# A change to a kernel

A Trainium2 kernel in raw Bass. Each change is traced through the code before it is run; then its result is given, and at the end why.

## The inputs

From the reference program:

~~~python
D_MODEL = 2048
BATCH = 1
SEQ = 256
DEPTH = 1
N_HEADS_MLA = 8
Q_LORA = 512
KV_LORA = 256
MLA_NOPE = 128
MLA_ROPE = 64
MLA_V = 128
MLA_QK = MLA_NOPE + MLA_ROPE
DIL_GROUPS = ((128, 1), (512, 4), (2048, 16))
N_DIL_GROUPS = len(DIL_GROUPS)
N_HEADS_DIL = 8
DIL_HEAD = 128
DIL_ROT = DIL_HEAD // 4
ROPE_THETA = 500000.0
D_FF = 5632
PLE_DIM = 256
EPS = 1e-6
Q_BLOCK = 128
NEG = -1e30
OFF_CQ = 0
OFF_CKV = OFF_CQ + Q_LORA
OFF_KR = OFF_CKV + KV_LORA
OFF_DIL = OFF_KR + MLA_ROPE
DIL_QKV = N_DIL_GROUPS * 3 * N_HEADS_DIL * DIL_HEAD
OFF_GATE = OFF_DIL + DIL_QKV
N_BRANCH = 2
D_IN = OFF_GATE + N_BRANCH * D_MODEL
kernel_name = "hybrid_mla_dilated_gated_macaron"
_drawn_inputs = setup_inputs
def setup_inputs(seed: int = 0) -> dict:
    key = jax.random.key(seed)
    ks = jax.random.split(key, 32)
    f32 = jnp.float32
    def nrm(k, shape, fan):
        return jax.random.normal(k, shape, f32) * fan ** -0.5
    def gain(k, shape):
        return 1.0 + 0.1 * jax.random.normal(k, shape, f32)
    Dp = DEPTH
    return {
        "x": jax.random.normal(ks[0], (BATCH, SEQ, D_MODEL), f32),
        "p": jax.random.normal(ks[1], (DEPTH, BATCH, SEQ, PLE_DIM), f32),
        "positions": jnp.arange(SEQ, dtype=jnp.int32)[None, :]
        + jax.random.randint(ks[2], (BATCH, 1), 0, 4096, dtype=jnp.int32),
        "g_ffn1": gain(ks[3], (Dp, D_MODEL)),
        "w1_gate": nrm(ks[4], (Dp, D_MODEL, D_FF), D_MODEL),
        "w1_up": nrm(ks[5], (Dp, D_MODEL, D_FF), D_MODEL),
        "w1_down": nrm(ks[6], (Dp, D_FF, D_MODEL), D_FF),
        "g_mix": gain(ks[7], (Dp, D_MODEL)),
        "w_in": nrm(ks[8], (Dp, D_MODEL, D_IN), D_MODEL),
        "g_cq": gain(ks[9], (Dp, Q_LORA)),
        "w_uq": nrm(ks[10], (Dp, Q_LORA, N_HEADS_MLA * MLA_QK), Q_LORA),
        "g_ckv": gain(ks[11], (Dp, KV_LORA)),
        "w_ukv": nrm(ks[12], (Dp, KV_LORA, N_HEADS_MLA * (MLA_NOPE + MLA_V)), KV_LORA),
        "g_q_mla": gain(ks[13], (Dp, MLA_QK)),
        "g_k_mla": gain(ks[14], (Dp, MLA_QK)),
        "g_q_dil": gain(ks[15], (Dp, N_DIL_GROUPS, DIL_HEAD)),
        "g_k_dil": gain(ks[16], (Dp, N_DIL_GROUPS, DIL_HEAD)),
        "w_br_mla": nrm(ks[17], (Dp, N_HEADS_MLA * MLA_V, D_MODEL), N_HEADS_MLA * MLA_V),
        "w_br_dil": nrm(ks[18], (Dp, N_HEADS_DIL * DIL_HEAD, D_MODEL), N_HEADS_DIL * DIL_HEAD),
        "w_o": nrm(ks[19], (Dp, D_MODEL, D_MODEL), D_MODEL),
        "g_ffn2": gain(ks[20], (Dp, D_MODEL)),
        "w2_gate": nrm(ks[21], (Dp, D_MODEL, D_FF), D_MODEL),
        "w2_up": nrm(ks[22], (Dp, D_MODEL, D_FF), D_MODEL),
        "w2_down": nrm(ks[23], (Dp, D_FF, D_MODEL), D_FF),
        "g_ple": gain(ks[24], (Dp, D_MODEL)),
        "w_ple_gate": nrm(ks[25], (Dp, D_MODEL, D_MODEL), D_MODEL),
        "w_ple_proj": nrm(ks[26], (Dp, PLE_DIM, D_MODEL), PLE_DIM),
    }
def setup_inputs(seed=0):
    import zlib
    import numpy as np
    out = dict(_drawn_inputs(seed))
    spreads = {}
    factors = {'g_cq': 6.361,
     'g_ckv': 4.235,
     'g_q_mla': 6.081,
     'g_k_mla': 6.695,
     'g_q_dil': 6.84,
     'g_k_dil': 7.211,
     'g_ple': 37.093,
     'g_ffn2': 3.411}
    for name, (base, spread) in spreads.items():
        noise = np.random.default_rng([zlib.crc32(name.encode()), seed]).standard_normal(out[name].shape)
        drawn = base * np.exp(spread * noise) if base else spread * noise
        out[name] = __import__('jax').numpy.asarray(drawn.astype(out[name].dtype))
    for name, factor in factors.items():
        out[name] = (out[name] * factor).astype(out[name].dtype)
    return out
~~~

## The kernel

This version passes the check below. Parts that the changes do not touch are left out, as marked.

~~~python
from contextlib import ExitStack
import concourse.bass as bass
from concourse import mybir
ALU = mybir.AluOpType
ACT = mybir.ActivationFunctionType
AX_X = mybir.AxisListType.X
F32 = mybir.dt.float32
# ... lines 8 to 13 stand in the diff
SLOTS = 4
UNIT = 1024
EPS = 1e-6
PRIMED = 1
WARM = 6
ROUND = 1.5 * 2.0 ** 23
TWO_PI_1 = 6.28125
TWO_PI_2 = 0.0019340515136718750
TWO_PI_3 = 6.283185307179586 - TWO_PI_1 - TWO_PI_2
PI_DOWN = 3.1415925
class Chain:
    def __init__(self, eng, sem):
        self.eng, self.sem, self.n, self.past = eng, sem, 0, 0
    def __call__(self, ins):
        ins.then_inc(self.sem, 1)
        self.n += 1
        self.eng.wait_ge(self.sem, self.past + self.n)
# ... lines 31 to 35 left out
def hybrid_layer(nc, out, x, p, positions, g_ffn1, w1_gate, w1_up, w1_down, g_mix, w_in, g_cq, w_uq,
# ... lines 37 to 39 left out
    _, S, D = x.shape
    FF = w1_gate.shape[2]
# ... lines 42 to 52 left out
    T, KD, KF = S // P, D // P, FF // P
# ... lines 54 to 57 left out
    FFN_TURNS, FFN_BODY = FF // BANK, 2 * KD // 2
    MERGE_TURNS, MERGE_BODY = D // BANK, 2 * (KD // 2 + H // 2)
    counts = [FFN_TURNS * FFN_BODY, 2 * KF, KD, KD, 2 * (LQ // P), 2 * (LKV // P),
              KD, 2 * GROUPS * KD, KD, MERGE_TURNS * MERGE_BODY, 2 * KD,
              FFN_TURNS * FFN_BODY, 2 * KF, 2 * (KD + PLE // P)]
# ... lines 63 to 69 left out
    assert sorted(DOWN_ORDER) == list(range(KF // 2))
    assert all(n % SLOTS == 0 for n in counts)
    with ExitStack() as ctx:
        def sem(name):
            return ctx.enter_context(nc.semaphore(name))
# ... lines 75 to 89 left out
        KB = 1024
        front = -(-nc.sbuf_base // KB) * KB
        base = front + 96 * KB
        room = nc.sbuf_top - base
        def whole(name, where, shape, dt=F32):
            return nc.alloc_sbuf_tensor_at(name, shape, dt, offset=front + where)
        res = whole("res", 0, [P, T, D])
        hT = whole("hT", 16 * KB, [P, KD, 2, S], F32R)
        hTh, hTl = hT[:, :, 0, :], hT[:, :, 1, :]
        raw = whole("raw", 48 * KB, [P, SLOTS, UNIT])
# ... lines 100 to 106 stand in the diff
            return nc.alloc_sbuf_tensor_at(name, shape, dt, offset=base + where)
        gq_mla = at("gq_mla", 101 * KB, [P, QK])
        aTh, aTl = at("aTh", 0, [P, KF, S], F32R), at("aTl", 44 * KB, [P, KF, S], F32R)
        aR = at("aR", 44 * KB, [P, KF, S])
        FH, FL = at("FH", 0, [P, 4, 3, P], F32R), at("FL", 6 * KB, [P, 4, 3, P], F32R)
        sums, ends = at("sums", 12 * KB, [P, 4, BANK]), at("ends", 20 * KB, [P, 4, BANK])
        TH, TL = at("TH", 28 * KB, [P, 4, BANK], F32R), at("TL", 36 * KB, [P, 4, BANK], F32R)
        whole_x, forms = at("whole_x", 28 * KB, [P, 3, 2, S]), at("forms", 36 * KB, [P, 4, 3, P])
        TH_d, TL_d = whole("TH_d", 16 * KB, [P, 4, BANK], F32R), whole("TL_d", 24 * KB, [P, 4, BANK], F32R)
        sums_d = whole("sums_d", 24 * KB, [P, 4, BANK])
        FH_d, FL_d, forms_d = [], [], []
        for q in range(len(DOWN_PAIRS)):
            place, where = (at, 97 * KB) if q == 0 else (whole, 32 * KB + (q - 1) * 3 * KB) if q < 6 else (at, 92 * KB)
            FH_d.append(place(f"FH_d{q}", where, [P, 3, P], F32R))
# ... lines 121 to 126 stand in the diff
        pos_i, pos_f = at("pos_i", 96 * KB + 768, [P, T], I32), at("pos_f", 96 * KB + 800, [P, T])
        q_tok, kv_tok = at("q_tok", 0, [P, T, H * QK]), at("kv_tok", 16 * KB, [P, T, H * (NOPE + HD)])
        cTh, cTl = at("cTh", 32 * KB, [P, NG, S], F32R), at("cTl", 38 * KB, [P, NG, S], F32R)
        nT = at("nT", 32 * KB, [P, H, 2, S])
        rh = at("rh", 48 * KB, [P, T, 2, H, ROPE])
        rT = at("rT", 56 * KB, [P, 2, H // 2, S])
        sq = at("sq", 56 * KB, [P, H * QK])
        tmpA, tmpB = at("tmpA", 62 * KB, [P, H, ROPE // 2]), at("tmpB", 63 * KB, [P, H, ROPE // 2])
        k_rot = at("k_rot", 96 * KB, [P, T, ROPE])
        c_tok = at("c_tok", 88 * KB, [P, T, LAT])
        prob_m, pT_m = at("prob_m", 88 * KB, [P, 2, 2 * P]), at("pT_m", 90 * KB, [P, 2 * P])
        om = at("om", 0, [P, H, 2, S], F32R)
        omh, oml = om[:, :, 0, :], om[:, :, 1, :]
        qT, kT = at("qT", 16 * KB, [P, H, GROUPS, S]), at("kT", 40 * KB, [P, H, GROUPS, S])
# ... lines 141 to 145 left out
        od = at("od", 16 * KB, [P, H, 2, S], F32R)
        odh, odl = od[:, :, 0, :], od[:, :, 1, :]
        mTh, mTl = at("mTh", 48 * KB, [P, KD, S], F32R), at("mTl", 64 * KB, [P, KD, S], F32R)
# ... lines 149 to 152 left out
        whole_m, forms_m = at("whole_m", 32 * KB, [P, 3, 2, S]), at("forms_m", 40 * KB, [P, 4, 3, P])
# ... lines 154 to 157 left out
        pTh, pTl = at("pTh", 18 * KB, [P, PLE // P, S], F32R), at("pTl", 20 * KB, [P, PLE // P, S], F32R)
        raw_in = [sem(f"raw_in{j}") for j in range(SLOTS)]
        hi_ready, lo_ready = sem("hi_ready"), sem("lo_ready")
        unit_done = sem("unit_done")
        x_first, x_in = sem("x_first"), [sem(f"x_in{j}") for j in range(4)]
        ident_in, row1_in, rows_in, consts_in, gains_in, p_in = (
            sem(n) for n in ("ident_in", "row1_in", "rows_in", "consts_in", "gains_in", "p_in"))
        ones_ready, gains_turned, gcol_ready, angles_ready, tables_ready = (
            sem(n) for n in ("ones_ready", "gains_turned", "gcol_ready", "angles_ready", "tables_ready"))
        ss_ready, var_ready, dev_ready, inv_ready = (sem(n) for n in ("ss_ready", "var_ready", "dev_ready", "inv_ready"))
        turned, tr_hi, tr_lo = sem("turned"), sem("tr_hi"), sem("tr_lo")
        sig_ready, am_ready, a_turned, a_raw, ah_ready, a_ready = (
            sem(n) for n in ("sig_ready", "am_ready", "a_turned", "a_raw", "ah_ready", "a_ready"))
# ... lines 171 to 176 stand in the diff
        uq_tok, ukv_tok, uq_tok_1, ukv_tok_1 = (sem(n) for n in ("uq_tok", "ukv_tok", "uq_tok_1", "ukv_tok_1"))
        mla_sq, mla_var, mla_dev, mla_inv, mla_scaled, q_rotated, mla_ready, mla_turned, rT_q, rT_k, nT_even, nT_odd = (
            sem(n) for n in ("mla_sq", "mla_var", "mla_dev", "mla_inv", "mla_scaled", "q_rotated", "mla_ready",
                             "mla_turned", "rT_q", "rT_k", "nT_even", "nT_odd"))
        dil_tok, dil_sq, dil_ss, dil_var, dil_dev, dil_ready, dil_turned, dil_T, dil_v = (
            sem(n) for n in ("dil_tok", "dil_sq", "dil_ss", "dil_var", "dil_dev", "dil_ready", "dil_turned",
                             "dil_T", "dil_v"))
        score_done, masked, exp_done, prob_ready, prob_turned, pT_ready, pv_done, o_hi, o_lo = (
            sem(n) for n in ("score_done", "masked", "exp_done", "prob_ready", "prob_turned", "pT_ready",
                             "pv_done", "o_hi", "o_lo"))
        gate_out, msig_ready, mprod_ready, m_sum, m_turned, mh_ready, m_ready = (
            sem(n) for n in ("gate_out", "msig_ready", "mprod_ready", "m_sum", "m_turned", "mh_ready", "m_ready"))
        m_forms_raw, m_forms_hi, m_forms_ready, m_p1_out, m_g1_free, m_ends = (
            sem(n) for n in ("m_forms_raw", "m_forms_hi", "m_forms_ready", "m_p1_out", "m_g1_free", "m_ends"))
        p_turned, p_hi, p_lo, psig_ready, psig_used, last_done, last_used, out_ready, out_done = (
            sem(n) for n in ("p_turned", "p_hi", "p_lo", "psig_ready", "psig_used", "last_done", "last_used",
                             "out_ready", "out_done"))
        dve_step = sem("dve_step")
        ssq = small[:, 0:4]
        var, dev, inv, nwt = (small[:, 4 + 2 * j:6 + 2 * j] for j in range(4))
        css, cvar, cdev, cinv, cnwt = (small[:, 12 + 4 * j:16 + 4 * j] for j in range(5))
        mss, mvar, mdev, minv, mnwt = (small[:, 32 + 32 * j:64 + 32 * j] for j in range(5))
        dss, dvar, ddev, dinv, dnwt = (small[:, 32 + 32 * j:48 + 32 * j] for j in range(5))
# ... lines 200 to 205 stand in the diff
        TURN_FASTS = len(FAST_TURNS) * len(FAST_PAIRS)
        FFN_FASTS = TURN_FASTS + 2 * len(DOWN_PAIRS)
        MERGE_PAIRS, GATES = (2, 4, 6), 2 * (KD // 2)
        FASTS = FFN_FASTS + (MERGE_TURNS - 1) * len(MERGE_PAIRS)
        def fasts(f, m, index=0):
            return f * FASTS + (m - 1) * len(FAST_PAIRS) + index
        def fast_merge(n):
            i, v = divmod(n - U_MERGE, MERGE_BODY)
            return 1 <= i < MERGE_TURNS and v < GATES and v // 2 in MERGE_PAIRS
# ... lines 215 to 217 left out
        def place_in(K, i):
            return 2 * DOWN_ORDER[i // 2] + i % 2 if K == KF else i
        def fast_down(K, i):
            return K == KF and i < K and DOWN_ORDER[i // 2] in DOWN_PAIRS
# ... lines 222 to 226 left out
        def left_blocks(K, k):
            if K == KF:
                return {39: (0,), 40: (1, 2), 41: (3,)}.get(k, ())
            return {6: (0,), 8: (1,), 10: (2,), 12: (3,)}.get(k, ())
        def free_bank(m):
            return 0 if m % 2 else 4
        items = [(h, t) for h in range(H) for t in range(T)]
        LAST = [(0, 0, BANK, 4), (0, BANK, UNIT, 5), (1, 0, BANK, 6), (1, BANK, BANK + S, 7), (1, BANK + S, UNIT, 0)]
# ... lines 235 to 238 left out
        def _(sp):
            def wide(n, j, w, k, c0, width=UNIT, waits=1):
                sp.wait_ge(lo_ready, n + waits - SLOTS)
                sp.dma_start(raw[:, j % SLOTS, 0:width], w[0, k * P:(k + 1) * P, ds(c0, width)])\
                  .then_inc(raw_in[j % SLOTS], 16)
            def square(n, j, w, k, c0, waits=1):
                if waits and not (isinstance(n, int) and n < SLOTS):
                    sp.wait_ge(lo_ready, n + waits - SLOTS)
                sp.dma_start(raw[:, j % SLOTS, :].rearrange("p (k c) -> p k c", k=2),
                             w[0, k * P:(k + 2) * P, ds(c0, BANK)].rearrange("(k p) c -> p k c", p=P))\
                  .then_inc(raw_in[j % SLOTS], 16)
            def load_x(quarter, c0=0, c1=BANK):
                landed = x_first if c1 == S else x_in[quarter]
                c0, c1 = quarter * BANK + c0, quarter * BANK + c1
                sp.dma_start(res[:, :, c0:c1], x[0, :, c0:c1].rearrange("(t p) c -> p t c", p=P))\
                  .then_inc(landed, 16)
            def load_gains():
                r0 = 0
                for g in (g_mix, g_ffn2, g_ple, g_cq, g_ckv, g_q_mla[:, 0:NOPE], g_k_mla[:, 0:NOPE]):
                    n = g.shape[1] // P
                    sp.dma_start(grow_rest[r0:r0 + n, :], g[0].rearrange("(k p) -> k p", p=P)).then_inc(rows_in, 16)
                    r0 += n
            def load_tables():
                sp.dma_start(freq[:, :], inverse_frequencies[0].partition_broadcast(P)).then_inc(consts_in, 16)
                with nc.allow_non_contiguous_dma(reason="256 positions"):
                    sp.dma_start(pos_i[:, :], positions[0].rearrange("(t p) -> p t", p=P)).then_inc(consts_in, 16)
                for dst, src in ((gq_mla, g_q_mla[0]), (gk_mla, g_k_mla[0])):
                    sp.dma_start(dst[:, :], src.partition_broadcast(P)).then_inc(gains_in, 16)
                for dst, src in ((gq_dil, g_q_dil[0]), (gk_dil, g_k_dil[0])):
                    sp.dma_start(dst[:, :, :], src.partition_broadcast(P)).then_inc(gains_in, 16)
                sp.dma_start(m_mla[:, :], mla_masks).then_inc(gains_in, 16)
                sp.dma_start(m_dil[:, :, :], dil_masks.rearrange("p (g c) -> p g c", g=GROUPS)).then_inc(gains_in, 16)
            def gate_up(u0, w_gate, w_up, f):
                for m in range(FFN_TURNS):
                    for v in range(FFN_BODY):
                        if f == 0 and m == 0 and v == 1:
                            load_x(0, S, BANK)
                        if f == 0 and m == 0 and v in (2, 3, 4):
                            load_x(v - 1)
                        if f == 0 and m == 0 and v == 4:
# ... lines 279 to 284 stand in the diff
                        square(u0 + n, v, w, 2 * p, m * BANK, 2 if before >= 0 and fast(before) and before % 2 == 0 else 1)
            def down(u0, w):
                for half in range(2):
                    for i in range(KF):
                        n, k, c0 = u0 + half * KF + i, place_in(KF, i), half * UNIT
                        waits = 2 if i % 2 == 0 and i >= SLOTS and fast_down(KF, i - SLOTS) else 1
                        if fast_down(KF, i):
                            square(n, i, w, k // 2 * 2, c0 + i % 2 * BANK, waits)
                        else:
                            wide(n, i, w, k, c0, UNIT, waits)
            def projection(u0, c0):
                for k in range(KD):
                    wide(u0 + k, k, w_in, k, c0)
            Q_COLS, K_COLS, V_COLS = (LAT + a * UNIT for a in range(3))
            load_x(0, 0, S)
# ... lines 300 to 312 left out
            with sp.Fori(0, GROUPS - 1) as g:
# ... lines 314 to 331 left out
            with sp.Fori(0, 2) as i:
# ... lines 333 to 344 left out
            for t in range(T):
                sp.wait_ge(res_ready, PRIMED + 12 + t + 1)
                sp.dma_start(out[0, t * P:(t + 1) * P, 0:UNIT], res[:, t, 0:UNIT]).then_inc(out_done, 16)
            for n, (t, c0, c1, b) in enumerate(LAST):
                sp.wait_ge(out_ready, n + 1)
                sp.dma_start(out[0, t * P:(t + 1) * P, UNIT + c0:UNIT + c1], res[:, t, UNIT + c0:UNIT + c1])\
                  .then_inc(out_done, 16)
            sp.wait_ge(out_done, (T + len(LAST)) * 16)
# ... lines 353 to 358 left out
        def _(pe):
# ... lines 360 to 384 left out
            def turn_blocks(src, b0, done):
                for c in range(BANK // P):
                    for t in range(T):
                        c0 = (c % 2) * S + t * P
                        mm = pe.transpose(ps[:, b0 + c // 2, c0:c0 + P], src[:, t, c * P:(c + 1) * P], ident[:, :])
                mm.then_inc(done, 1)
            def turn(src, pairs, b0):
                for n, p in enumerate(pairs):
                    for s in range(2):
                        for t in range(T):
                            mm = pe.transpose(ps[:, b0 + n, s * S + t * P:s * S + (t + 1) * P],
# ... lines 396 to 409 left out
            def gate_up(u0, f):
                r = 2 * f
                for j in range(KD // 2):
# ... lines 413 to 419 left out
                        n = 3 * KD + NG + 2
                        pe.transpose(ps[:, 7, 0:n], grow_rest[:, :], ident[0:n, 0:n]).then_inc(gains_turned, 1)
                    square_unit(u0 + j, j, 2 * j, hTh, hTl, 0, KD)
                pe.wait_ge(gcol_ready, 2)
                for j in range(KD // 2):
                    square_unit(u0 + KD // 2 + j, j, 2 * j, hTh, hTl, 4, KD)
                for m in range(1, FFN_TURNS):
                    if m in FAST_TURNS:
                        fast_turn(u0, f, m)
# ... lines 429 to 435 stand in the diff
                        pe.wait_ge(am_ready, T * (f * FFN_TURNS + m))
                        pe.wait_ge(ends_ready, 2 * (f + 1) * len(FAST_TURNS))
                        turn_blocks(gs, 2, a_turned)
                    square_unit(u0 + m * FFN_BODY + j, j, 2 * (j % 8), hTh, hTl, 6 - 2 * (j // 8), KD)
            def fast_turn(u0, f, m):
                u, b0, b1 = u0 + m * FFN_BODY, free_bank(m), free_bank(m + 1)
# ... lines 442 to 453 stand in the diff
                            pe.wait_ge(ups_out, f + 1)
                        else:
                            pe.wait_ge(ends_ready, 2 * (f * len(FAST_TURNS) + m - 1))
                    if p in FAST_PAIRS:
                        q = FAST_PAIRS.index(p)
                        forms = [(FH[:, a, q, :], FL[:, a, q, :]) for a in range(4)]
                        fast_pair(u + 2 * p, 2 * p, p, hTh, hTl, forms, TH, TL, q == 0, q == len(FAST_PAIRS) - 1,
                                  b0, b0 + 2, b0 + 1, b1, fasts(f, m, q))
                    else:
                        square_unit(u + 2 * p, 2 * p, 2 * p, hTh, hTl, b0, KD)
                        square_unit(u + 2 * p + 1, 2 * p + 1, 2 * p, hTh, hTl, b0 + 2, KD)
            def fast_pair(n, j, p, hi, lo, forms, sum_hi, sum_lo, first, last, b0, c12, c21, b1, count):
# ... lines 466 to 479 left out
                product(b1, block(ka, 0), weights(s, 0), first, last).then_inc(unit_done, 1)
# ... lines 481 to 483 left out
                product(b1 + 2, S3, T3, first, last)
                product(b1 + 3, S1, T1, first, last)
                pe.wait_ge(TL_ready, 2 * count + 2)
                product(b1 + 1, S2, T2, first, last)
                product(c21, block(kb, 1), T4, False, False).then_inc(fast_done, 1)
            def down(u0, hi, lo, K, r, ready, blocks, last_turn):
                chunks = 0
                for half in range(2):
                    for i in range(K):
# ... lines 493 to 498 left out
                        if half == 1 and i == 0 and K == KF:
                            pe.wait_ge(g1_out, r - 1 + 1)
                        if half == 1 and i == (39 if K == KF else 6):
                            pe.wait_ge(res_ready, PRIMED + 4 * (r - 1) + 2)
                            if K == KF:
                                pe.wait_ge(g1_out, r - 1 + 2)
                            turn(res, LEFT, 0)
                        n, b0, b1 = u0 + half * K + i, 4 * half, 4 - 4 * half
                        if not fast_down(K, i):
                            wide_unit(n, i, k, hi, lo, b0, UNIT, k + 1 if i == K - 1 else KF + 1)
                        elif i % 2 == 0:
                            p, q = k // 2, DOWN_PAIRS.index(k // 2)
                            if q == 0 and half == 0:
                                pe.wait_ge(a_raw, (r // 2 + 1) * FFN_TURNS)
# ... lines 513 to 517 left out
                            forms.append((hi[:, k, P:S], lo[:, k, P:S]))
                            fast_pair(n, i, p, hi, lo, forms, TH_d, TL_d, q == 0, q == len(DOWN_PAIRS) - 1,
                                      b0, b0 + 1, b0 + 2, b1, fasts_down(r, half, i))
            def last_a(f):
                pe.wait_ge(am_ready, (f + 1) * T * FFN_TURNS)
                pe.wait_ge(a_raw, (f + 1) * FFN_TURNS - 1)
                turn_blocks(gs, 6, a_turned)
            def last_m():
                pe.wait_ge(m_sum, MERGE_TURNS)
                turn_blocks(gs, 6, m_turned)
# ... lines 528 to 574 left out
            pe.wait_ge(sig_ready, T * FFN_TURNS)
            down(U_DOWN1, aTh, aTl, KF, 1, a_ready, 0, lambda: last_a(0))
# ... lines 577 to 600 left out
            def turn_heads(heads):
                for h in heads:
# ... lines 603 to 605 left out
                    for t in range(T):
                        mm = pe.transpose(ps[:, b, S + t * P:S + (t + 1) * P], kv_tok[:, t, c0:c0 + NOPE], ident[:, :])
# ... lines 608 to 615 left out
            for k in range(KD):
                if k == 10:
# ... lines 618 to 620 left out
                    for a in range(2):
                        for h2 in range(H // 2):
                            for t in range(T):
                                c0 = (h2 % 2) * S + t * P
# ... lines 625 to 651 left out
            def qk_pass(s, a, u0, at_last=None):
                for k in range(KD):
                    if k == KD - 1 and at_last:
                        at_last()
                    if k == 11:
                        pe.wait_ge(dil_ready, PRIMED + 2 * s)
                        for h in range(H):
                            for t in range(T):
                                c0 = (4 - 4 * a) * BANK + h * S + t * P
                                mm = pe.transpose(flat[:, c0:c0 + P], tok[:, t, h * HD:(h + 1) * HD], ident[:, :])
                        mm.then_inc(dil_turned, 1)
                    wide_unit(u0 + k, k, k, hTh, hTl, 4 * a, UNIT, KD)
# ... lines 664 to 700 left out
            for i in range(1, MERGE_TURNS):
# ... lines 702 to 706 left out
                for p in range(KD // 2):
# ... lines 708 to 716 left out
                    else:
                        square_unit(u + 2 * p, 2 * p, 2 * p, hTh, hTl, 0, KD)
                        if p == 0:
                            pe.wait_ge(m_sum, i)
                            pe.wait_ge(m_ready, PRIMED + i - 1)
                            turn_blocks(gs, 6, m_turned)
# ... lines 723 to 731 left out
            pe.wait_ge(sig_ready, 2 * T * FFN_TURNS)
            down(U_DOWN2, aTh, aTl, KF, 3, a_ready, FFN_TURNS, lambda: last_a(1))
            j = 0
            for h in range(2):
                if h:
                    pe.wait_ge(psig_ready, 2)
                for k in range(KD):
                    if h == 0:
# ... lines 740 to 742 left out
                        if k == 10:
                            pe.wait_ge(p_in, 16)
                            pe.wait_ge(tr_lo, 2 * PAIRS[3] + KD)
                            for t in range(T):
                                for c in range(PLE // P):
                                    mm = pe.transpose(ps[:, 5, c * S + t * P:c * S + (t + 1) * P],
# ... lines 749 to 772 left out
        def _(act):
# ... lines 774 to 776 left out
            act.activation(early[:, :], ones[:, 0:1], ACT.Copy)
            def split(n, j):
# ... lines 779 to 783 left out
                act.activation(wh[:, j % SLOTS, :], raw[:, j % SLOTS, :], ACT.Copy).then_inc(hi_ready, 1)
# ... lines 785 to 789 left out
            def high(dst, g0, before, pairs, b0):
                for n, p in enumerate(pairs):
                    act.wait_ge(turned, before + p + 1)
                    for s in range(2):
                        k = 2 * p + s
                        act.activation(dst[:, k, :], ps[:, b0 + n, s * S:(s + 1) * S], ACT.Copy,
# ... lines 796 to 819 left out
            def gate_up(u0, f):
                for n in range(FFN_TURNS * FFN_BODY):
                    m, v = divmod(n, FFN_BODY)
                    target = n + SLOTS
                    if fast(target) and target % 2:
                        half_split(u0 + target, target)
                        sums_high(fasts(f, target // FFN_BODY, FAST_PAIRS.index(target % FFN_BODY // 2)), sums, TH)
                    else:
                        ahead(u0 + n, n)
                    if m == 0:
                        entry(2 * f, v)
                        if f == 0 and v == KD // 2 - 2:
                            act.wait_ge(gains_turned, 2)
                            act.activation(gcol[:, KD:], ps[:, 7, 0:3 * KD + NG + 2], ACT.Copy).then_inc(gcol_ready, 1)
                        if v == 12:
                            act.wait_ge(forms_raw, f + 1)
                            act.activation(FH[:, :, :, :], forms[:, :, :, :], ACT.Copy).then_inc(forms_hi, 1)
                    if m in FAST_TURNS:
# ... lines 838 to 845 stand in the diff
                    else:
                        if v == KD // 2 - 1:
                            act.wait_ge(unit_done, u0 + n + 1)
                            act.wait_ge(inv_ready, 2 * f + 1)
                            silu(f, m, [ps[:, 6 + t if m else t, :] for t in range(T)])
                        if m == 0 and v == FFN_BODY - 1:
                            act.wait_ge(unit_done, u0 + n + 1)
                            act.activation(ends[:, 2:4, :], ps[:, 4:6, :], ACT.Copy).then_inc(ups_out, 1)
                        if m and v == 4:
                            turned_out(f, m - 1, 2)
                        if m and v in CHUNK_HIGHS:
                            chunk_high(f, CHUNK_HIGHS.index(v))
            def half_split(n, j):
                s = j % SLOTS
                act.wait_ge(raw_in[s], 16 * (n // SLOTS + 1))
                act.wait_ge(unit_done, n - (SLOTS - 1))
                act.activation(wh[:, s, BANK:UNIT], raw[:, s, BANK:UNIT], ACT.Copy).then_inc(hi_ready, 1)
            def sums_high(count, src, dst):
                for a in range(2):
                    act.wait_ge(sums_ready, 2 * count + a + 1)
                    if count and a == 0:
                        act.wait_ge(fast_done, count)
                    act.activation(dst[:, 2 * a:2 * a + 2, :], src[:, 2 * a:2 * a + 2, :], ACT.Copy).then_inc(TH_ready, 1)
            def silu(f, m, gates):
                if f + m:
# ... lines 871 to 878 stand in the diff
                act.wait_ge(a_raw, f * FFN_TURNS + i + 1)
                for count, q, p in down_forms(2 * f + 1, i):
                    act.wait_ge(a_forms_raw, count + 1)
                    act.activation(FH_d[q][:, :, :], forms_d[q][:, :, :], ACT.Copy).then_inc(a_forms_hi, 1)
                act.activation(aTh[:, 4 * i:4 * i + 4, :], aR[:, 4 * i:4 * i + 4, :], ACT.Copy).then_inc(ah_ready, 1)
            def last_a(f, k):
                if k == 2:
                    turned_out(f, FFN_TURNS - 1, 6)
                if k % 4 == 1 and k < 12:
                    chunk_high(f, EARLY_CHUNKS + k // 4)
            def turned_high(n, i, ready, dst, done):
                act.wait_ge(ready, n + 1)
                act.activation(dst[:, ds(i * 4, 4), :].rearrange("p k s -> p (k s)"), banks(6, UNIT), ACT.Copy)\
# ... lines 892 to 895 left out
            def down(u0, K, r, last_turn, meanwhile=None):
                for half in range(2):
                    for k in range(K):
                        n, target = u0 + half * K + k, k + SLOTS
# ... lines 900 to 913 left out
            def v_tile(g, b0):
                act.wait_ge(unit_done, (U_V0, U_V1, U_V2)[g] + KD)
                act.activation(vd[:, g, 0:UNIT], banks(b0, UNIT), ACT.Copy, scale=inv[:, 0:1]).then_inc(dil_v, 1)
            def square_heads(t, src, step, width):
# ... lines 918 to 923 left out
                elif t:
# ... lines 925 to 936 left out
            def attention(first, prob, pT, oh, n_keys, scale, turned_bank, out_bank, between):
                def out_high(u):
                    h, t = items[u]
                    act.wait_ge(pv_done, first + u + 1)
                    act.activation(oh[:, h, t * P:(t + 1) * P], ps[:, out_bank + u % 2, 0:P], ACT.Copy)\
                       .then_inc(o_hi, 1)
                for u, (h, t) in enumerate(items):
# ... lines 944 to 948 left out
                    act.activation(pT[:, 0:n], banks(turned_bank, n), ACT.Copy).then_inc(pT_ready, 1)
# ... lines 950 to 957 left out
            act.activation(gcol[:, 0:KD], ps[:, 2, 0:KD], ACT.Copy).then_inc(gcol_ready, 1)
# ... lines 959 to 969 left out
            down(U_DOWN1, KF, 1, lambda k: last_a(0, k), tables)
# ... lines 971 to 974 left out
            for t in range(T):
                act.activation(c_tok[:, t, :], banks(2 * t, LAT), ACT.Copy, scale=inv[:, t:t + 1]).then_inc(lat_tok, 1)
# ... lines 977 to 990 left out
            for h in range(2):
                for k in range(LQ // P):
                    ahead(U_UQ + h * (LQ // P) + k, k)
                act.activation(q_tok[:, 0, h * HQ:(h + 1) * HQ], banks(4 * h, HQ), ACT.Copy).then_inc(uq_tok, 1)
            for h in range(2):
# ... lines 996 to 999 left out
                act.activation(kv_tok[:, 0, h * HK:(h + 1) * HK], banks(4 * h, HK), ACT.Copy).then_inc(ukv_tok, 1)
            for k in range(KD):
# ... lines 1002 to 1011 left out
                if k in (3, 4, 5, 6):
# ... lines 1013 to 1015 left out
                    for h in range(H):
# ... lines 1017 to 1019 left out
                        last = act.activation(v, v, ACT.Copy, scale=minv[:, c:c + 1])
                    last.then_inc(mla_scaled, 1)
                if k == 9:
                    act.wait_ge(mla_turned, 1)
                    act.activation(rT[:, 0, :, :].rearrange("p h s -> p (h s)"), banks(4, UNIT), ACT.Copy)\
                       .then_inc(rT_q, 1)
                if k in (11, 13):
                    for h in range((k - 11) * 2, (k - 11) * 2 + 4, 2):
                        act.wait_ge(mla_turned, 2 + h + 1)
                        for a in range(2):
                            ins = act.activation(nT[:, h, a, :], ps[:, 4 + h % 4, a * S:(a + 1) * S], ACT.Copy,
# ... lines 1031 to 1035 left out
            def evict(s, a):
                act.wait_ge(dil_turned, PRIMED + s)
                for t in range(T):
                    act.activation(tok[:, t, :], banks(4 * a + 2 * t, UNIT), ACT.Copy, scale=inv[:, t:t + 1])\
# ... lines 1040 to 1043 left out
            def follow(s, a, g, k):
                if k == 2:
                    root(dvar, ddev, dil_var, s + 1, dil_dev)
                if k == 11:
                    act.wait_ge(dil_turned, PRIMED + s + 1)
                    for e in range(2):
                        heads = slice(e * H // 2, (e + 1) * H // 2)
                        act.activation((qT, kT)[a][:, heads, ds(g, 1), :].rearrange("p h a s -> p h (a s)"),
                                       banks(4 * a + 2 * e, UNIT).rearrange("p (h s) -> p h s", s=S), ACT.Copy)\
# ... lines 1053 to 1076 left out
            def first_gates(u):
                ahead(U_MERGE + u, u)
                if u == KD // 2 - 1:
                    act.wait_ge(unit_done, U_MERGE + KD // 2)
                    for t in range(T):
                        last = act.activation(sg_first[:, t, :], ps[:, 2 + t, :], ACT.Copy, scale=inv[:, t:t + 1])
                    last.then_inc(gate_out, 1)
            attention(len(items), prob_d, pT_d, odh, GROUPS, SCALE_DIL, 6, 0, first_gates)
            def gate(b0, units, products):
                act.wait_ge(unit_done, units)
# ... lines 1087 to 1092 left out
            for j in range(KD, MERGE_BODY):
# ... lines 1094 to 1097 left out
                if j == MERGE_BODY - 4:
                    act.wait_ge(m_forms_raw, 1)
                    act.wait_ge(mprod_ready, PRIMED + 1)
                    act.activation(FH_m[:, :, :, :], forms_m[:, :, :, :], ACT.Copy).then_inc(m_forms_hi, 1)
            for i in range(1, MERGE_TURNS):
                for v in range(MERGE_BODY):
# ... lines 1104 to 1112 left out
                    if v == 2 * MERGE_PAIRS[-1] + 1:
                        act.wait_ge(fast_done, fasts_merge(n) + 1)
                        act.wait_ge(mprod_ready, PRIMED + 2 * i)
                        act.activation(ends_m[:, 0, :], ps[:, 4, :], ACT.Copy).then_inc(m_p1_out, 1)
# ... lines 1117 to 1125 left out
            down(U_DOWN2, KF, 3, lambda k: last_a(1, k))
# ... lines 1127 to 1129 left out
            for h in range(2):
                for k in range(KD + PLE // P):
# ... lines 1132 to 1135 left out
                    if h == 0 and k == 10:
                        act.wait_ge(p_turned, 1)
                        act.activation(pTh[:, :, :], ps[:, 5, :].rearrange("p (k s) -> p k s", s=S), ACT.Copy).then_inc(p_hi, 1)
# ... lines 1139 to 1149 left out
        def _(dve):
# ... lines 1151 to 1163 left out
            def rest(dst, hi, g0, before, pairs, b0):
                for n, p in enumerate(pairs):
                    dve.wait_ge(tr_hi, 2 * (before + p) + 2)
                    for s in range(2):
                        k = 2 * p + s
                        dve.scalar_tensor_tensor(out=dst[:, k, :], in0=ps[:, b0 + n, s * S:(s + 1) * S],
# ... lines 1170 to 1173 left out
                if j == 1:
                    rest(hTl, hTh, r * KD, PAIRS[r], RIGHT, 4)
                if j == (2 if r else 5):
                    dve.wait_ge(ss_ready, 4 * r + 4)
                    chain(dve.tensor_tensor(var, ssq[:, 0:2], ssq[:, 2:4], ALU.add))
                    dve.tensor_scalar(var, var, 1.0 / D, EPS, ALU.mult, ALU.add).then_inc(var_ready, 1)
                    rsqrt(var, dev, inv, nwt, dev_ready, r + 1).then_inc(inv_ready, 1)
                    dve.wait_ge(inv_ready, r + 1)
            def gate_up(u0, f):
                for n in range(FFN_TURNS * FFN_BODY):
                    m, v = divmod(n, FFN_BODY)
                    target = n + SLOTS
                    if m in FAST_TURNS and v == FFN_BODY - 1:
                        turn_ends(u0 + n + 1, m)
                    if fast(target) and target % 2:
                        half_split(u0 + target, target)
                        sums_rest(fasts(f, target // FFN_BODY, FAST_PAIRS.index(target % FFN_BODY // 2)), sums, TH, TL)
                    else:
                        ahead(u0 + n, n)
                    if fast(target) and target % 2 == 0:
                        sums_of(u0 + target + 1, target % SLOTS,
                                fasts(f, target // FFN_BODY, FAST_PAIRS.index(target % FFN_BODY // 2)), sums, TL_ready, 2)
                    if v == 0 and m:
                        finish_block(f, m - 1, [ends[:, 2 + t, :] for t in range(T)])
                    if m == 0:
                        entry(2 * f, v)
                        if 8 <= v <= 12:
                            make_forms(f, v - 8)
                    if m in FAST_TURNS and v == 2 * FAST_PAIRS[-1] + 1:
                        first_ends(f, m)
                    if m not in FAST_TURNS:
                        if m and v == FFN_BODY - 1:
                            dve.wait_ge(unit_done, u0 + n + 1)
# ... lines 1207 to 1211 left out
            def make_forms(f, step):
# ... lines 1213 to 1215 left out
                A21, A22 = (whole_x[:, :, k, P:S] for k in range(2))
# ... lines 1217 to 1245 left out
            def sums_rest(count, src, hi, dst):
                for a in range(2):
                    dve.wait_ge(TH_ready, 2 * count + a + 1)
                    dve.tensor_tensor(dst[:, 2 * a:2 * a + 2, :], src[:, 2 * a:2 * a + 2, :],
                                      hi[:, 2 * a:2 * a + 2, :].bitcast(F32), ALU.subtract).then_inc(TL_ready, 1)
            def first_ends(f, m):
                b1 = free_bank(m + 1)
                dve.wait_ge(p1_out, f * len(FAST_TURNS) + m)
                chain(dve.tensor_tensor(ends[:, 3, :], ps[:, b1 + 1, :], ends[:, 0, :], ALU.add))
                both = ends[:, 3, :].unsqueeze(1).to_broadcast([P, 2, BANK])
                chain(dve.tensor_tensor(ends[:, 1:3, :], ps[:, b1 + 2:b1 + 4, :], both, ALU.add))
                dve.tensor_tensor(ends[:, 3, :], ps[:, b1 + 3, :], ends[:, 1, :], ALU.add).then_inc(g1_free, 1)
            def turn_ends(units, m):
                dve.wait_ge(unit_done, units)
                b0 = free_bank(m)
                for a in range(2):
# ... lines 1262 to 1269 stand in the diff
                    dve.wait_ge(ups_out, f + 1)
                for t in range(T):
                    dve.wait_ge(sig_ready, T * (f * FFN_TURNS + m) + t + 1)
                    dve.scalar_tensor_tensor(out=gs[:, t, :], in0=ups[t], scalar=inv[:, t:t + 1], in1=sg[:, t, :],
                                             op0=ALU.mult, op1=ALU.mult).then_inc(am_ready, 1)
            def chunk_forms(f, i):
                for count, q, p in down_forms(2 * f + 1, i):
                    dve.wait_ge(a_raw, f * FFN_TURNS + i + 1)
                    if q == 1:
                        dve.wait_ge(unit_done, (U_DOWN1, U_DOWN2)[f])
                    A11, A21, A12, A22 = (aR[:, 2 * p + k, t * P:(t + 1) * P] for k in range(2) for t in range(T))
# ... lines 1281 to 1285 left out
            def chunk_rest(f, i):
# ... lines 1287 to 1290 left out
                dve.wait_ge(ah_ready, f * FFN_TURNS + i + 1)
                dve.tensor_tensor(aTl[:, 4 * i:4 * i + 4, :], aR[:, 4 * i:4 * i + 4, :],
# ... lines 1293 to 1298 left out
            def down_ends(r, half, factor):
                b1 = 4 - 4 * half
# ... lines 1301 to 1308 left out
                add(b1, out[:, 0, :, :], [P, 2, BANK])
                chain(add(b1, out[:, 1, :, :], [P, 2, BANK]))
                add(b1 + 1, out[:, 0, 1, :], [P, BANK])
                chain(add(b1 + 1, out[:, 1, :, :], [P, 2, BANK]))
                chain(add(b1 + 2, out[:, 1, :, :], [P, 2, BANK]))
                add(b1 + 3, out[:, :, 1, :], [P, T, BANK]).then_inc(g1_out, 1)
# ... lines 1315 to 1322 left out
            def down(u0, K, r, factor, last_turn, meanwhile=None):
                for half in range(2):
                    for k in range(K):
                        if k == K - 1:
                            dve.wait_ge(unit_done, u0 + half * K + K)
# ... lines 1328 to 1331 left out
                        n, target = u0 + half * K + k, k + SLOTS
# ... lines 1333 to 1343 left out
                        if K == KF and k == LAST_FAST + 1:
# ... lines 1345 to 1419 left out
            down(U_DOWN1, KF, 1, 0.5, lambda k: last_a(0, k), angles)
# ... lines 1421 to 1465 left out
            for k in range(KD):
# ... lines 1467 to 1499 left out
                if k in (11, 13):
                    for h in range((k - 11) * 2 + 1, (k - 11) * 2 + 5, 2):
                        dve.wait_ge(mla_turned, 2 + h + 1)
                        for a in range(2):
                            ins = dve.tensor_scalar(nT[:, h, a, :], ps[:, 4 + h % 4, a * S:(a + 1) * S],
# ... lines 1505 to 1564 left out
            def product(n, b0, src, dst, units):
                dve.wait_ge(msig_ready, n)
                dve.wait_ge(unit_done, units)
# ... lines 1568 to 1570 left out
            def merged(i):
                dve.wait_ge(mprod_ready, PRIMED + 2 * i + 2)
                dve.tensor_tensor(gs[:, :, :], gs[:, :, :], am[:, :, :], ALU.add).then_inc(m_sum, 1)
            def merge_forms(step):
# ... lines 1575 to 1577 left out
                A21, A22 = (whole_m[:, :, k, P:S] for k in range(2))
# ... lines 1579 to 1599 left out
            def turn_ends_m(units):
                dve.wait_ge(unit_done, units)
# ... lines 1602 to 1604 left out
            for j in range(KD, MERGE_BODY):
# ... lines 1606 to 1610 left out
                if j == KD + H // 2 - 1:
                    dve.wait_ge(pv_done, 2 * len(items))
                    dve.wait_ge(prob_turned, 2 * len(items))
                    product(1, 4, sg_first, gs, U_MERGE + j + 1)
            for i in range(1, MERGE_TURNS):
                for v in range(MERGE_BODY):
# ... lines 1617 to 1634 left out
                    if v == GATES + H // 2 - 1:
                        dve.wait_ge(m_turned, i)
                        product(2 * i + 1, 4, ends_m[:, 0:2, :], gs, n + 1)
            down(U_WO, KD, 2, 1.0, last_m)
            gate_up(U_GU2, 1)
            down(U_DOWN2, KF, 3, 0.5, lambda k: last_a(1, k))
            j = 0
            for h in range(2):
                for k in range(KD + PLE // P):
# ... lines 1644 to 1647 left out
                    if h == 0 and k == 10:
                        dve.wait_ge(p_hi, 1)
                        dve.tensor_tensor(pTl[:, :, :], ps[:, 5, :].rearrange("p (k s) -> p k s", s=S),
# ... lines 1651 to 1672 left out
    P, NEG, THETA = 128, -1e30, 500000.0
# ... lines 1674 to 1702 left out
~~~

## The check

Each version is built for the chip and then run in the instruction-level simulator with its race detector on. The run must end, and the outputs must be finite and agree with the reference within bounds. A version can fail by a data race, a semaphore race, a deadlock, NaN or inf, wrong values, a read of memory that it has not written, or a refusal by the build. The simulator fills memory that was never written with NaN and refuses most reads of bytes that still belong to an earlier tile.

## Change 1, to the kernel above

~~~diff
--- before.py
+++ after.py
@@ -8,6 +8,7 @@
 F32R = mybir.dt.float32r
 BF16 = mybir.dt.bfloat16
 I32 = mybir.dt.int32
+U16 = mybir.dt.uint16
 ds = bass.ds
 P = 128
 BANK = 512
@@ -100,7 +101,7 @@
         wh = whole("wh", 64 * KB, [P, SLOTS, UNIT], F32R)
         wl = whole("wl", 80 * KB, [P, SLOTS, UNIT], F32R)
         def at(name, where, shape, dt=F32):
-            size = 4
+            size = 2 if dt == U16 else 4
             for n in shape[1:]:
                 size *= n
             assert where + size <= room, (name, where, size, room)
@@ -121,6 +122,8 @@
             FL_d.append(place(f"FL_d{q}", where + 3 * KB // 2, [P, 3, P], F32R))
             forms_d.append(place(f"forms_d{q}", where + 3 * KB // 2, [P, 3, P]))
         sg, gs = at("sg", 88 * KB, [P, T, BANK]), at("gs", 92 * KB, [P, T, BANK])
+        gs_16, aR_16 = at("gs_16", 92 * KB, [P, T, BANK, 2], U16), at("aR_16", 44 * KB, [P, KF, S, 2], U16)
+        planes, planes_T = at("planes", 88 * KB, [P, T, 2, BANK], U16), at("planes_T", 92 * KB, [P, 2, 4, S], U16)
         junk = at("junk", 88 * KB, [P, UNIT])
         grow_1, grow_rest = at("grow_1", 16 * KB, [KD, P]), at("grow_rest", 17 * KB, [3 * KD + NG + 2, P])
         angle, turns, freq = (at(n, 96 * KB + 256 * j, [P, NF]) for j, n in enumerate(("angle", "turns", "freq")))
@@ -171,6 +174,7 @@
         forms_raw, forms_hi, forms_ready, sums_ready, TH_ready, TL_ready, fast_done, p1_out, g1_free, ends_ready, ups_out, a_forms_raw, a_forms_hi, a_forms_ready, g1_out = (
             sem(n) for n in ("forms_raw", "forms_hi", "forms_ready", "sums_ready", "TH_ready", "TL_ready", "fast_done",
                              "p1_out", "g1_free", "ends_ready", "ups_out", "a_forms_raw", "a_forms_hi", "a_forms_ready", "g1_out"))
+        planes_ready, planes_in = sem("planes_ready"), sem("planes_in")
         res_ready = sem("res_ready")
         lat_tok, lat_ss, lat_var, lat_dev, lat_ready = (
             sem(n) for n in ("lat_tok", "lat_ss", "lat_var", "lat_dev", "lat_ready"))
@@ -200,6 +204,7 @@
         s_max, s_bias, s_sum, s_inv = (small[:, 192 + 16 * j:208 + 16 * j] for j in range(4))
         kss_m = small[:, 10:12]
         FAST_TURNS, FAST_PAIRS = range(1, FFN_TURNS - 1), (1, 3, 5)
+        LATE_BLOCKS = FFN_TURNS - len(FAST_TURNS)
         def fast(n):
             m, v = divmod(n, FFN_BODY)
             return n < FFN_TURNS * FFN_BODY and m in FAST_TURNS and v // 2 in FAST_PAIRS
@@ -279,6 +284,12 @@
                             load_gains()
                         if f == 0 and m == 1 and v == 0:
                             load_tables()
+                        if m in FAST_TURNS and v == FFN_BODY - 3:
+                            sp.wait_ge(planes_ready, f * len(FAST_TURNS) + m)
+                            for t in range(T):
+                                sp.dma_start_transpose(planes_T[:, :, :, t * P:(t + 1) * P].rearrange("p b k s -> p (b k) s"),
+                                                       planes[:, t, :, :].rearrange("p b c -> p (b c)"))\
+                                  .then_inc(planes_in, 16)
                         n = m * FFN_BODY + v
                         p, w = (v // 2, (w_gate, w_up)[v % 2]) if m in FAST_TURNS else (v % 8, (w_gate, w_up)[v // 8])
                         before = n - SLOTS
@@ -429,7 +440,6 @@
                 last_of_turns(u0, f)
             def last_of_turns(u0, f):
                 m = FFN_TURNS - 1
-                pe.wait_ge(a_raw, f * FFN_TURNS + m - 1)
                 pe.wait_ge(g1_free, (f + 1) * len(FAST_TURNS))
                 for j in range(FFN_BODY):
                     if j == 4:
@@ -442,12 +452,8 @@
                 if m == 1:
                     pe.wait_ge(sig_ready, T * (f * FFN_TURNS + 1))
                 else:
-                    pe.wait_ge(a_raw, f * FFN_TURNS + m - 1)
+                    pe.wait_ge(g1_free, f * len(FAST_TURNS) + m - 1)
                 for p in range(KD // 2):
-                    if p == KD // 2 - 1:
-                        pe.wait_ge(am_ready, T * (f * FFN_TURNS + m))
-                        pe.wait_ge(g1_free, f * len(FAST_TURNS) + m)
-                        turn_blocks(gs, b1, a_turned)
                     if p == FAST_PAIRS[0]:
                         pe.wait_ge(forms_ready, f + 1)
                         if m == 1:
@@ -838,8 +844,10 @@
                         if v == 2 * FAST_PAIRS[-1] + 1:
                             act.wait_ge(fast_done, fasts(f, m + 1))
                             act.activation(ends[:, 0, :], ps[:, free_bank(m + 1), :], ACT.Copy).then_inc(p1_out, 1)
+                        if v == 4:
+                            halves_apart(f, m - 1)
                         if v == FFN_BODY - 3:
-                            turned_out(f, m - 1, free_bank(m + 1))
+                            halves_together(f, m - 1)
                         if v == FFN_BODY - 1:
                             act.wait_ge(ends_ready, 2 * (f * len(FAST_TURNS) + m) - 1)
                             silu(f, m, [ends[:, t, :] for t in range(T)])
@@ -871,8 +879,16 @@
                     act.wait_ge(am_ready, T * (f * FFN_TURNS + m))
                 for t in range(T):
                     act.activation(sg[:, t, :], gates[t], ACT.Silu, scale=inv[:, t:t + 1]).then_inc(sig_ready, 1)
+            def halves_apart(f, i):
+                act.wait_ge(am_ready, T * (f * FFN_TURNS + i + 1))
+                act.activation(planes[:, :, 0, :], gs_16[:, :, :, 0], ACT.Copy)
+                act.activation(planes[:, :, 1, :], gs_16[:, :, :, 1], ACT.Copy).then_inc(planes_ready, 1)
+            def halves_together(f, i):
+                act.wait_ge(planes_in, 16 * T * (f * len(FAST_TURNS) + i + 1))
+                act.activation(aR_16[:, 4 * i:4 * i + 4, :, 0], planes_T[:, 0, :, :], ACT.Copy)
+                act.activation(aR_16[:, 4 * i:4 * i + 4, :, 1], planes_T[:, 1, :, :], ACT.Copy).then_inc(a_raw, 1)
             def turned_out(f, i, b0):
-                act.wait_ge(a_turned, f * FFN_TURNS + i + 1)
+                act.wait_ge(a_turned, f * LATE_BLOCKS + i + 1 - len(FAST_TURNS))
                 act.activation(aR[:, 4 * i:4 * i + 4, :].rearrange("p k s -> p (k s)"), banks(b0, UNIT), ACT.Copy)\
                    .then_inc(a_raw, 1)
             def chunk_high(f, i):
@@ -1262,8 +1278,10 @@
                     dve.tensor_tensor(ends[:, 2 * a:2 * a + 2, :], ps[:, b0 + 2 * a:b0 + 2 * a + 2, :],
                                       ends[:, 2 * a:2 * a + 2, :], ALU.add).then_inc(ends_ready, 1)
             def finish_block(f, m, ups):
-                if f + m:
-                    dve.wait_ge(a_turned, f * FFN_TURNS + m)
+                if 1 <= m <= len(FAST_TURNS):
+                    dve.wait_ge(a_raw, f * FFN_TURNS + m)
+                elif f + m:
+                    dve.wait_ge(a_turned, f * LATE_BLOCKS + max(0, m - len(FAST_TURNS)))
                 if m in FAST_TURNS:
                     dve.wait_ge(ends_ready, 2 * (f * len(FAST_TURNS) + m))
                 if m == 0:
~~~

### Trace

1. The hunks in order.
- `U16` is added, and `at` counts 2 bytes for it.
- `gs_16` (92 KB) aliases `gs`, and `aR_16` (44 KB) aliases `aR`. `planes` (88 KB) lies on `sg`, and `planes_T` (92 KB) lies on `gs`.
- Semaphores `planes_ready` and `planes_in` and the constant `LATE_BLOCKS` are new.
- SP issues two transposing DMAs per fast turn at v = 13.
- PE loses the `a_raw` waits in `last_of_turns` and at the turn start. The latter becomes `g1_free`, and the block turn at p = 7 goes with its `am_ready` and `g1_free` waits.
- ACT gains `halves_apart` at v = 4 and `halves_together` at v = 13. `turned_out` counts with `LATE_BLOCKS`.
- DVE's `finish_block` chooses between `a_raw` and `a_turned`.

2. Sizes. FFN_TURNS = 5632/512 = 11, FAST_TURNS = 1..9, LATE_BLOCKS = 2, FFN_BODY = 16. `planes` is 2·2·512·2 = 4096 bytes, 88 to 92 KB. `planes_T` is 2·4·256·2 = 4096 bytes, 92 to 96 KB. `gs_16` is 4096 bytes, and `aR_16` is 44·256·2·2 = 45056 bytes, 44 to 88 KB. Each ends where its older alias ends, so the room assertion sees nothing larger.

3. Are the values kept? ACT computes in fp32. A uint16 up to 65535 is exact there, and a Copy without scale returns it. The low half goes to plane 0 and back to index 0, the high half to 1. All operands are in SBUF, so the narrow PSUM write rule is not involved. Addresses are 2-byte aligned, and the patterns have at most three dims with partitions in dim 0.

4. Is the layout right? The source of transpose t is [128, 1024] with column b·512 + k·128 + p. The destination is [128, 8, 128]: b steps 1024 elements and k steps 256, so `(b k)` merges to eight steps of 256. Blockwise transposition gives `planes_T[p,b,k,t*128+s] = planes[s,t,b,k*128+p]`. The old `turn_blocks` placed block c, tile t at column c·256 + t·128, so the layout agrees. On the DMA page of the Trainium skill, the transpose needs an HWDGE issuer, an SBUF destination, 2-byte elements, partitions in a multiple of 16 and 32-byte alignment. SP, 128 partitions and 256-byte offsets meet that. The page names bf16 and fp16; whether the builder takes uint16, and its convention for a three-dim output, are not printed. All the transposes shown come from SP, so no second transposing stream is visible.

5. Semaphore counts. `planes_ready` rises once per fast turn: at f=0, m=1 SP wants 1; at m=9 it wants 9; at f=1, m=1 it wants 10. `planes_in` rises by 32 a turn: `halves_together(f, m-1)` wants 32·(9f+m), which is 32, 160 at m=5, 288 at m=9, and 576 at the end. Could a later DMA fill an earlier count? The next pair needs the next `planes_ready`, which ACT raises only after passing this wait. The full count also means that both DMAs landed.

6. `a_raw` and `a_turned`. Fast turns 1..9 deliver blocks 0..8, so `a_raw` is 9; `turned_out` adds blocks 9 and 10, making 11, as the chunk code and `down` expect. PE turns only block 9 (`last_of_turns`) and block 10 (`last_a`). `turned_out` wants 2f + i + 1 − 9: 1 and 2 at f=0, 3 and 4 at f=1. Other waits on `a_turned` in omitted lines cannot be checked.

7. Who orders rewrites of `gs`? `finish_block(f,m)` at turn m+1, v=0 waits `a_raw >= 11f+m` for m=1..9. At m=1 that is block 0 read out of `planes_T`; at m=9 it is block 8. At m=10 it waits `a_turned >= 2f+1`, PE's read of block 9. At f=1, m=0 it waits 2, the last turn of f=0. The DMA writes over `gs` after `planes_ready`, which rises on the second of ACT's two reads; ACT is strict FIFO. ACT's reads follow `am_ready >= 2(11f+m)`, both tiles of block m−1. These waits cover every rewrite from one turn to the next within a call of `gate_up`.

8. Who orders `sg`? DVE's reads end before `am_ready`, so `planes` may be written at v=4. `silu` writes `sg` at v=15 on ACT, after ACT passed `planes_in` at v=13, when both DMAs had finished reading. `junk` and `c_tok` share the address but belong to other phases.

9. What did the removed PE waits protect? Turn m uses b0 = `free_bank(m)` and b1 = `free_bank(m+1)`, 0 and 4 alternating. At m=2, b0 = 4 holds turn 1's group-1 banks 4..7. ACT copies bank 4, and DVE reads 5..7 in `first_ends`, then raises `g1_free` to 1. The new wait is `g1_free >= 9f+m-1` = 1, before any write. At m=9 it is 8. Banks b1..b1+3 are entered at p=1 behind `ends_ready >= 2(9f+m-1)`, after `turn_ends` drained them. The `a_raw` wait guarded only evacuation of transposes that are no longer made. PE no longer reads `gs` there, so `am_ready` is not needed.

10. Turn 10: `g1_free >= 9(f+1)` frees banks 4..7 for gates and ups. Transposes into banks 2 and 3 wait for block 9's `am_ready` and `ends_ready >= 18(f+1)`. For m=1 the `sig_ready` and `ups_out` waits remain.

11. Is there a cycle? SP stops before loading unit (m,13). ACT reaches `halves_apart` at v=4 after handling unit (m,8), already loaded. It needs DVE's `finish_block` at v=0, which needs units near (m,5), `sig_ready` from ACT's previous v=15 and `a_raw` from its previous v=13. SP then issues both transposes before unit (m,13). ACT at v=13 first handles unit (m+1,1), whose load waits only for `lo_ready` of unit (m,13). PE needs `g1_free` from DVE at v=11 of the previous turn. Every arrow points backwards.

12. Writes to `aR_16` at f=1 fall on `mTh` and `mTl` bytes. ACT at turn 1, v=13 has already passed `unit_done` waits beyond the output projection. Readers wait on `a_raw`, attached to the second half's activation, after the first in FIFO order.

13. No printed line gives a fault. The riskiest new access is the transposing DMA writing `planes_T` over `gs`; `sp.wait_ge(planes_ready, f * len(FAST_TURNS) + m)` closes its start, and `finish_block`'s `a_raw` wait closes the reuse. What remains uncertain is the builder accepting uint16 and the three-dim output, then an unseen `a_turned` wait. The forecast is a pass.

Verdict before the run: it passes the check (chance of passing: 77 in 100).

### Result

The version read memory that it had not written, or went out of bounds.

~~~text
RuntimeError: Attempt to read data for sbuf tensor gs_16_92 (id: 61) accessed memory that's potentially conflicting with
  - gs_91 (line 108, 
~~~

## Trying a fix

The message says that a read through `gs_16_92` met bytes still belonging to `gs_91`. The visible number, line 108, goes with `gs_91` and is the return in `at`; the rest is cut. DVE's `finish_block` writes both tiles of `gs` in fp32 and raises `am_ready`. At turn 1, v = 4, `halves_apart` then reads the same 4096 bytes through `gs_16`, a separate allocation at 92 KB that nothing writes. The order is waited for; the owner is wrong. The change's `gs_16, aR_16` line set it off. `aR_16` repeats the slip in reverse: `halves_together` writes it, while `chunk_high` and `chunk_forms` read `aR`. The repair has to keep each buffer under one tensor, so both names become uint16 views of `gs` and `aR`. Mending that one line leaves every use unchanged.

~~~diff
--- before.py
+++ after.py
@@ -123,5 +123,6 @@
             forms_d.append(place(f"forms_d{q}", where + 3 * KB // 2, [P, 3, P]))
         sg, gs = at("sg", 88 * KB, [P, T, BANK]), at("gs", 92 * KB, [P, T, BANK])
-        gs_16, aR_16 = at("gs_16", 92 * KB, [P, T, BANK, 2], U16), at("aR_16", 44 * KB, [P, KF, S, 2], U16)
+        gs_16 = gs[:, :, :].bitcast(U16).rearrange("p t (c b) -> p t c b", b=2)
+        aR_16 = aR[:, :, :].bitcast(U16).rearrange("p k (s b) -> p k s b", b=2)
         planes, planes_T = at("planes", 88 * KB, [P, T, 2, BANK], U16), at("planes_T", 92 * KB, [P, 2, 4, S], U16)
         junk = at("junk", 88 * KB, [P, UNIT])
~~~

The reads now go through `gs` and the writes through `aR`, at the same addresses and steps, so the ownership refusal should go in both directions. No count, wait or space total changes. The main risk is `bitcast`, printed so far only between types of 4 bytes: it must double the last dimension for uint16. The transposing DMA's layout and its data have not yet been exercised by the failing run and could hide a second fault. A pass is more likely than not. Chance of passing: 72 in 100.

The patched version failed with a data race.

~~~text
RaceCondition: Single-core race (core 0)
WRITE(ends_61) without proper synchronization with prior op READ(ends_61) which is DVE instruction #384, but this WRITE is only synchronized with DVE instructions through #383.
Prior Instruction I-18810 : DVE TensorTensor wait:S[dve_step]>=52 out=[dt.float32@ends_61_set+1536:[[2048, 128], [1, 512]]] in=[dt.float32@ps_set+3584:[[4096, 128], [1, 512]], dt.float32@ends_61_set+512:[[2048, 128], [1, 512]]] op=AluOpType.add  update:S[g1_free]++1
Current Instruction I-18818 : DVE TensorTensor wait:S[unit_done]>=160 out=[dt.float32@ends_61_set:[[2048, 128], [1, 1024]]] in=[dt.float32@ps_set:[[4096, 128], [1, 1024]], dt.float32@ends_61_set:[[2048, 128], [1, 1024]]] op=AluOpType.add  update:S[ends_ready]++1
~~~

### A second try, on top of the first

The first fault is gone: the run got past the `gs`/`gs_16` refusal and shows an order that it had hidden. Instruction #384 is the last add of `first_ends(0, 9)`: it reads `ends[:, 1, :]` and raises `g1_free`. The current write is `turn_ends(160, 9)`, since 9·16 + 15 + 1 = 160, filling `ends[:, 0:2, :]`. Before the change PE waited `g1_free >= 9f + m` at p = 7, so the last `unit_done` came after #384. The change deleted that wait; trace steps 9 and 10 counted only the PSUM banks. Earlier turns likely escape because `sums_of` at v = 14 synchronises DVE again; turn 10 has no sums. DVE has to see its own `g1_free` before `turn_ends`. Waiting there covers both halves of `ends` and both calls of `gate_up`, without holding PE back.

~~~diff
--- before.py
+++ after.py
@@ -1202,4 +1202,5 @@
                     target = n + SLOTS
                     if m in FAST_TURNS and v == FFN_BODY - 1:
+                        dve.wait_ge(g1_free, f * len(FAST_TURNS) + m)
                         turn_ends(u0 + n + 1, m)
                     if fast(target) and target % 2:
~~~

At f = 0, m = 9 the wait asks for 9, which #384 itself raises at v = 11, so the write at v = 15 is ordered after the read; at f = 1 it asks for 10 to 18. The increment always comes earlier on the same engine, so no cycle appears. The next one follows the wait, so no semaphore race does either. What remains is the transposed layout, whose values are compared only at the end, and orders in left-out lines of the later phases. Chance of passing: 77 in 100.

The patched version passed the check.

The first run shows the alias refusal gone and the second shows the race gone; neither ran on a chip. The patch cures both faults and keeps PE's early start; the added wait was not tested without the views. The second cause's "DVE has to see its own `g1_free`" is too narrow: restoring PE's deleted wait would also order the pair. Its account of earlier turns guesses at `sums_of`, whose body is left out.

## Why change 1 failed

Two rules decide the case. The first is the checker's, given with the task: it refuses "most reads of bytes that still belong to an earlier tile", and the run shows that a separately allocated alias counts as another tile. Before the change, `gs` and `aR` were each written and read under one name.

The second is the race detector's: in the run after the first try, a DVE write was refused because no wait had shown an earlier DVE read to be complete, although both stand in program order. PE's `g1_free` wait at p = 7 had carried that order through `unit_done`. The same wait covered the sum in `ends[:, 3, :]`, which `first_ends` writes and `turn_ends` reads in its second add.

For the alias only the checker objects. The SBUF page of the Trainium skill describes an operand as a start address with step and count pairs, without a tensor name, and `am_ready` orders the write before the read. A chip would fetch the same bytes (not run).

The trace in hindsight. Step 2 is where the first cause slipped by. It computed that `gs_16` and `aR_16` end where their older aliases end and concluded only that "the room assertion sees nothing larger". Equal addresses were taken as equal ownership. Step 7 then ordered "ACT's reads" after `am_ready` without asking under which name DVE had written. The printed code showed it: `gs_16 = at("gs_16", ...)` has no writer, and `hi[:, 2 * a:2 * a + 2, :].bitcast(F32)` already showed the view form.

Step 9 is where the second slipped by. It asked what the removed PE waits protected and answered for the PSUM banks and for PE's read of `gs`. It did not ask what `unit_done` had carried back to DVE through `pe.wait_ge(g1_free, f * len(FAST_TURNS) + m)`: the end of `first_ends`, whose accesses to `ends` meet those of `turn_ends` on the same engine. The wait that the change put at the turn start, for `9f+m-1`, covers only the previous turn.

Step 13's "No printed line gives a fault" therefore fails on the alias and on the missing order, each of which a run reported. The patched version has the views and `dve.wait_ge(g1_free, f * len(FAST_TURNS) + m)` before `turn_ends`.

To carry over. When a change adds a second name over existing SBUF bytes to read or write them as another dtype, check that the name is a view of the tensor that wrote them; this checker refuses most reads through a separate allocation of bytes last written under another name, even when semaphores order the accesses. Reusing the address is accepted where each name reads only what was written under it and the accesses are ordered, as `planes` over `sg` does in the patched version. When a change removes a wait on one engine, check also what that engine's later increments had proved to the others, an engine's own earlier instructions included.
